# Two-layer trunk: gated FFNs, RWKV with differential attention, NSA with mLSTM

A Trainium2 kernel in Tile, and a series of changes to it. Each change is traced through the code, then its result is given.

The kernel keeps 512 tokens by 1024 features as eight feature-major tiles and runs two layers, each an FFN, a mixer and a second FFN. Wide projections split operands into a rounded high part and a residue, and TensorE sums three products into PSUM banks chosen by stream or in turn. ScalarE does lookups and copies, VectorE the elementwise work, GpSimd some memsets and sums, and DMA queues load weights into small rings. Each phase opens a pool in which a name is a tag with `self.bufs.get(name, 1)` slots; a later tile of a tag takes a slot once every access of the slot's earlier tile is done. Semaphores are derived from the recorded tile accesses, and extra no-sync edges keep lookups behind the table load they need.

## The inputs

The reference program's inputs, by name, type and shape:

~~~text
x: float32 [1, 512, 1024]
ffa_norm: float32 [2, 1024]
ffa_gate: float32 [2, 1024, 2816]
ffa_up: float32 [2, 1024, 2816]
ffa_down: float32 [2, 2816, 1024]
mix_norm: float32 [2, 1024]
ffb_norm: float32 [2, 1024]
ffb_gate: float32 [2, 1024, 2816]
ffb_up: float32 [2, 1024, 2816]
ffb_down: float32 [2, 2816, 1024]
ab_w_in: float32 [1, 1024, 3328]
ab_w_out: float32 [1, 1024, 1024]
diff_lam: float32 [1, 4, 64]
diff_subln: float32 [1, 128]
rwkv_mu: float32 [1, 1792]
rwkv_w0: float32 [1, 512]
rwkv_w2: float32 [1, 64, 512]
rwkv_a0: float32 [1, 512]
rwkv_a2: float32 [1, 64, 512]
rwkv_g2: float32 [1, 128, 512]
rwkv_kk: float32 [1, 512]
rwkv_ka: float32 [1, 512]
rwkv_rk: float32 [1, 8, 64]
rwkv_lnw: float32 [1, 512]
rwkv_lnb: float32 [1, 512]
cd_w_in: float32 [1, 1024, 2848]
cd_w_out: float32 [1, 1024, 1024]
nsa_pe_k: float32 [1, 32, 64]
nsa_w1_k: float32 [1, 2048, 256]
nsa_w2_k: float32 [1, 256, 64]
nsa_pe_v: float32 [1, 32, 64]
nsa_w1_v: float32 [1, 2048, 256]
nsa_w2_v: float32 [1, 256, 64]
mlstm_conv_w: float32 [1, 4, 512]
mlstm_conv_b: float32 [1, 512]
mlstm_ig_b: float32 [1, 4]
mlstm_fg_b: float32 [1, 4]
mlstm_norm: float32 [1, 512]
final_norm: float32 [1024]
~~~

## The kernel

This version passes the check below. Parts that the changes do not touch are left out, as marked.

~~~python
import math
from contextlib import ExitStack, contextmanager, nullcontext
import numpy as np
import concourse.bass as bass
import concourse.tile as tile
from concourse import mybir
F32 = mybir.dt.float32
FR = mybir.dt.float32r
BF = mybir.dt.bfloat16
AF = mybir.ActivationFunctionType
ALU = mybir.AluOpType
AX = mybir.AxisListType
P = 128
T = 512
NT = T // P
D = 1024
KD = D // P
DFF = 2816
NF = DFF // P
HF = NF // 2
EPS = 1e-6
NEG = -1e30
LC = 64
NCH = T // LC
EH = math.exp(-0.5)
N_CMP = 31
LEVELS = (2, 4, 8, 16)
def _rope(pos):
    inv = (10000.0 ** (-np.arange(0, 64, 2, dtype=np.float32) / 64)).astype(np.float32)
    ang = np.asarray(pos, np.float32)[:, None] * inv[None, :]
    ang = np.concatenate([ang, ang], axis=-1).astype(np.float32)
    sgn = np.concatenate([-np.ones(32, np.float32), np.ones(32, np.float32)])
    cos, sin = np.cos(ang).T, np.sin(ang).T
    return np.tile(cos, (2, 1)), np.tile(sin, (2, 1)), np.tile(sin * sgn[:, None], (2, 1))
def _pack(parts):
    cols, at = [], {}
    n = 0
    for name, a in parts:
        a = np.asarray(a, np.float32).reshape(P, -1)
        at[name] = (n, a.shape[1])
        n += a.shape[1]
        cols.append(a)
    return np.ascontiguousarray(np.concatenate(cols, axis=1)), at
def _constants():
# ... lines 45 to 55 left out
    rwkv = [
# ... lines 57 to 61 left out
        ("reset", np.tile((np.arange(T) % LC != 0), (P, 1))),
# ... lines 63 to 66 left out
    valid = np.zeros((P, NT, 32), bool)
    valid[:, :, :N_CMP] = end[None, None, :] <= tok
    nsa = [
        ("ccos", np.concatenate([ccos, np.zeros((P, 1))], axis=1)),
# ... lines 71 to 75 left out
CONST = _constants()
HALF = (slice(0, 64), slice(64, 128))
LAM0 = 0.8 - 0.6 * math.exp(-0.3 * 0)
H64 = lambda ap: ap.rearrange("p (c t) -> p c t", t=LC)
BUFS = {
    "": {"raw": 3, "wsp": 3, "tmp": 3},
    "ffn": {"xi": NT, "xn": 2, "fr": 2, "g": 2, "u": 2, "hhi": HF, "hlo": HF},
    "m0": {"rkv": 4, "wag": 2, "tr": 4, "pc": 2, "AR": 2, "Sr0": 2, "Sr1": 2, "X": 3, "Y": 2, "w1": 2, "S": 7, "Sq": 2,
           "bonus": 1, "dq": 1, "dk": 1, "sm_m": 4, "sm_e": 2, "smT": 1, "z": 4, "ss": 2, "junk": 1},
    "m1": {"mqk": 4, "og": 4, "pair": 2, "mz": 3, "pe": 2, "pe_raw": 2, "nqs": 2, "nk": 2, "nkl": 2, "nv": 2, "ce": 2, "cst": 2, "nz": 3, "ethi": 2,
           "etlo": 2, "sm_m": 2, "sm_e": 5, "mvt": 1},
}
BANKS = {"mm": 2, "s": 2, "t": 2, "ov": 1, "ms": 1}
TURNS = ("mm", "s", "t", "ov", "mm", "s", "t", "ms")
STREAMS0 = {"mm": "mm", "pi": "s", "s": "t", "pc": "ov", "py": "ms", "aux": "ms"}
STREAMS1 = {"aux": "ms", **{n: n for n in BANKS}}
AHEAD = {"inv": 200, "chain": 700}
# ... lines 93 to 96 left out
ORDER1 = [("v", 0), ("kvc", 0), ("k", 0), ("q", 0), ("q", 1), ("comp", 0), ("gates", 0), ("v", 1), ("q", 2),
          ("q", 3), ("og", 0), ("k", 1), ("nsa", 3), ("qk", 0), ("qk", 1), ("qk", 2), ("nsa", 2), ("og", 1), ("og", 2),
          ("qk", 3), ("og", 3), ("act", 0), ("val", 0), ("head", 0), ("nsa", 1), ("val", 1), ("head", 1), ("nsa", 0), ("val", 2),
          ("head", 2), ("val", 3), ("head", 3), ("outc", 0), ("outm", 0)]
OUT_LAST = ORDER1[-1][0]
SCALE_DVE = ((1, 1), (3, 1))
class Trunk:
    def __init__(self, ctx, tc, a):
        self.tc, self.nc, self.a = tc, tc.nc, a
        nc = self.nc
        pool = lambda name, bufs, **kw: ctx.enter_context(tc.tile_pool(name=name, bufs=bufs, **kw))
# ... lines 108 to 120 left out
        main = self.cp.tile([P, arr.shape[1]], F32, name="c_main")
# ... lines 122 to 124 left out
        self.eps = self.cp.tile([P, 1], F32, name="eps")
        nc.vector.memset(self.eps, EPS)
        self.identb = self.cp.tile([P, P], BF, name="identb")
        self.causal = self.cp.tile([P, 2 * P], BF, name="causal")
    @contextmanager
    def phase(self, name, streams):
        with self.tc.tile_pool(name=name, bufs=1, reuse_waits="tile") as pool:
            self.pool, self.streams, self.turn, self.bufs = pool, streams, 0, BUFS[name]
            yield pool
    def psum(self, stream="mm"):
        if isinstance(self.streams, dict):
            tag = self.streams[stream]
        elif stream == "aux":
            tag = TURNS[-1]
        else:
            tag = self.streams[self.turn % len(self.streams)]
            self.turn += 1
        return self.ps.tile([P, T], F32, name="ps", tag="ps_" + tag, bufs=BANKS[tag])
    def temp(self):
        return self.tmp.tile([P, T], F32, name="t", tag="t")
    def tile(self, name, shape=(P, T), dt=F32):
        return self.pool.tile(list(shape), dt, name=name, bufs=self.bufs.get(name, 1))
    def behind(self, ins, before):
        for b in before:
            self.tc.add_manual_dep(ins.ins, b.ins.name, mybir.DependencyInfo(
                mybir.DependencyClass.NoSync, mybir.DependencyReason.DATA), reason="table")
        return ins
    def act(self, *args, **kw):
        ins = self.nc.scalar.activation(*args, **kw)
        if self.table is not None:
            self.behind(ins, [self.table])
        self.looked_up.append(ins)
    def use_table(self, name):
        load = self.nc.scalar.preload_act_table_set(name)
        self.table = self.behind(load, self.looked_up)
        self.looked_up = []
    def log_exp_table(self):
        self.use_table("natural_log_exp_and_others")
    def load_const(self, pool, name):
        arr, at = CONST[name]
        t = pool.tile([P, arr.shape[1]], F32, name=f"c_{name}")
        self.nc.sync.dma_start(t, self.a[f"c_{name}"])
        return {k: t[:, o:o + n] for k, (o, n) in at.items()}, at
    def load_vectors(self, rows, dma):
        nc = self.nc
        total = sum(n for _, _, n in rows)
        vr = self.tile("vr", (total, P))
# ... lines 172 to 177 left out
        vecs = self.cp.tile([P, total], F32, name="vecs_" + rows[0][0])
# ... lines 179 to 183 left out
    def late_vectors(self):
# ... lines 185 to 201 left out
        ], self.nc.gpsimd.dma_start)
    def vec(self, name, i):
        return self.vecs[name][:, i:i + 1]
    def mm3(self, out, w, x, start, stop):
        mm = self.nc.tensor.matmul
        mm(out, w[0], x[0], start=start, stop=False)
        mm(out, w[0], x[1], start=False, stop=False)
        mm(out, w[1], x[0], start=False, stop=stop)
    def weights(self, srcs, shape):
        nc = self.nc
        n = shape[0] * shape[1]
        view = lambda t: t[:, :n].rearrange("p (k c) -> p k c", k=shape[0])
        raw = self.raw.tile([P, D], F32, name="wraw")
        if sum(src[1].shape[-1] * src[1].shape[0] for src in srcs) < shape[1] * P:
            nc.gpsimd.memset(raw, 0.0)
        for c, src, *r0 in srcs:
            r0 = r0[0] if r0 else 0
            nc.sync.dma_start(view(raw)[r0:r0 + src.shape[0], :, c:c + src.shape[-1]], src)
        hi = self.wsp.tile([P, D], FR, name="whi")
        lo = self.wsp.tile([P, D], FR, name="wlo")
        nc.scalar.activation(hi[:, :n], raw[:, :n], AF.Copy)
        nc.vector.tensor_sub(lo[:, :n], raw[:, :n], hi[:, :n].bitcast(F32))
        return view(hi), view(lo)
    def column_weights(self, w, *cols):
        if len(cols) == 1 and isinstance(cols[0], int):
            cols = ((0, cols[0], P),)
        return self.weights([(o, w[:, c:c + n].rearrange("(k p) c -> p k c", p=P)) for o, c, n in cols], (KD, P))
    def split_x(self, src, k, scale=None):
        nc = self.nc
        hi = self.xwp.tile([P, T], FR, name="xhi", tag="xhi")
        lo = self.xwp.tile([P, T], FR, name="xlo", tag="xlo")
        if scale is None:
            nc.scalar.activation(hi, src, AF.Copy)
            nc.vector.tensor_sub(lo, src, hi.bitcast(F32))
        else:
            nc.scalar.activation(hi, src, AF.Copy, scale=scale)
            nc.vector.scalar_tensor_tensor(lo, src, scale, hi.bitcast(F32), op0=ALU.mult, op1=ALU.subtract)
        return hi, lo
    def set_x(self, k, xt, norm=None):
        nc = self.nc
        self.x[k], self.norm_next = xt, norm is not None
        if norm is not None:
            self.xw[k] = self.split_x(xt, k, norm(k))
        self.add_square(k)
        if k == KD - 1 and norm is not None:
            self.set_rstd()
    def add_square(self, k):
        nc = self.nc
        sq = self.temp()
        nc.scalar.activation(sq, self.x[k], AF.Square)
        if k == 0:
            self.acc = sq
        else:
            (nc.gpsimd if self.norm_next and self.rstd is not None else nc.vector).tensor_add(self.acc, self.acc, sq)
    def set_rstd(self):
        nc = self.nc
        p = self.psum("aux")
        with self.tc.high_priority(-70):
            nc.tensor.matmul(p, self.ones, self.acc, start=True, stop=True)
        s = self.temp()
        self.act(s, p, AF.Sqrt, bias=self.eps, scale=1.0 / D)
        self.rstd = self.cp.tile([P, T], F32, name="rstd")
        nc.vector.reciprocal(self.rstd, s)
    def load_x(self, norm, first=()):
        nc, a = self.nc, self.a
        self.load_main(0, P)
        xs = [self.tile("xi", (P, D)) for t in range(NT)]
        nc.sync.dma_start(xs[0], a["x"][0, :P, :])
        self.load_vectors([("ffa", a["ffa_norm"].rearrange("l (r p) -> (l r) p", p=P), 16)], nc.sync.dma_start)
        for t in range(1, NT):
            nc.sync.dma_start(xs[t], a["x"][0, t * P:(t + 1) * P, :])
        ps = [self.psum("mm" if k < KD - 1 else "aux") for k in range(KD)]
        for k, p in enumerate(ps):
            for t in range(NT):
                nc.tensor.transpose(p[:, t * P:(t + 1) * P], xs[t][:, k * P:(k + 1) * P], self.ident)
        def keep(k):
            self.x[k] = self.xp.tile([P, T], F32, name="x")
            if k % 2:
                nc.vector.tensor_copy(self.x[k], ps[k])
            else:
                nc.scalar.activation(self.x[k], ps[k], AF.Copy)
        self.ready = []
        for k, p in enumerate(ps):
            self.xw[k] = self.split_x(p, k, norm(k))
            if k < len(first):
                self.ready.append(self.column_weights(first[k], 0))
                keep(k)
        for k in range(len(first), KD):
            keep(k)
    def after_load(self):
        nc = self.nc
        self.load_main(P, 4 * P)
        for k in range(KD):
            self.add_square(k)
        self.set_rstd()
        nc.vector.tensor_copy(self.identb, self.ident)
        nc.vector.memset(self.causal[:, :P], 0.0)
        nc.vector.tensor_copy(self.causal[:, P:], self.main("causal"))
        self.late_vectors()
    def ffn(self, wg, wu, wd, norm, load=None, out=None):
        nc = self.nc
        with self.phase("ffn", TURNS if load is None else TURNS[:-1]):
            if load is not None:
                self.load_x(load, (wg, wu))
            for half in range(2):
                hs = []
                for i in range(HF):
# ... lines 309 to 311 left out
                    cut = KD - 1 if ft == 0 else KD
                    for k0, k1 in ((0, cut), (cut, KD)):
                        for p, w in zip((pg, pu), ws):
                            for k in range(k0, k1):
                                self.mm3(p, (w[0][:, k], w[1][:, k]), self.xw[k], k == 0, k == KD - 1)
                    if self.rstd is None:
                        self.after_load()
                    g = self.tile("g")
                    nc.vector.tensor_mul(g, pg, self.rstd)
                    self.act(g, g, AF.Silu)
                    u = self.tile("u")
                    nc.vector.tensor_mul(u, pu, self.rstd)
                    nc.vector.tensor_mul(u, u, g)
                    hi, lo = self.tile("hhi", dt=FR), self.tile("hlo", dt=FR)
                    nc.scalar.activation(hi, u, AF.Copy)
                    nc.vector.tensor_sub(lo, u, hi.bitcast(F32))
                    hs.append((hi, lo))
                for dp in range(0, KD, 2):
                    if out is not None and half and dp == KD - 2:
                        self.last_down(wd, dp, hs, out)
                        continue
                    pd = [self.psum(), self.psum()]
                    for i0 in range(0, HF, 4):
                        n = min(4, HF - i0)
                        r0 = (half * HF + i0) * P
                        w = self.weights([(0, wd[r0:r0 + n * P, dp * P:dp * P + 256].rearrange(
                            "(k p) c -> p k c", p=P))], (n, 256))
                        for j, p in enumerate(pd):
                            for i in range(n):
                                self.mm3(p, (w[0][:, i, j * P:j * P + P], w[1][:, i, j * P:j * P + P]), hs[i0 + i],
                                         i0 + i == 0, i0 + i == HF - 1)
                    for j, p in enumerate(pd):
                        x = self.x[dp + j]
                        nc.vector.scalar_tensor_tensor(x, p, 0.5, x, op0=ALU.mult, op1=ALU.add)
                        if half:
                            self.set_x(dp + j, x, norm)
                            if out is not None:
                                self.finish_part(dp + j, range(NT))
    def last_down(self, wd, dp, hs, out):
        nc = self.nc
        ws = []
        for i0 in range(0, HF, 4):
            n = min(4, HF - i0)
            r0 = (HF + i0) * P
            ws.append(self.weights([(0, wd[r0:r0 + n * P, dp * P:dp * P + 256].rearrange("(k p) c -> p k c", p=P))], (n, 256)))
        for th in range(2):
            cols, tiles = slice(256 * th, 256 * th + 256), range(2 * th, 2 * th + 2)
            pd = [self.psum()[:, :256] for _ in range(2)]
            for i in range(HF):
                w, h = ws[i // 4], [t[:, cols] for t in hs[i]]
                for j, p in enumerate(pd):
                    self.mm3(p, (w[0][:, i % 4, j * P:j * P + P], w[1][:, i % 4, j * P:j * P + P]), h, i == 0, i == HF - 1)
            for j, p in enumerate(pd):
                x = self.x[dp + j][:, cols]
                nc.vector.scalar_tensor_tensor(x, p, 0.5, x, op0=ALU.mult, op1=ALU.add)
                sq = self.temp()[:, :256]
                nc.scalar.activation(sq, x, AF.Square)
                nc.vector.tensor_add(self.acc[:, cols], self.acc[:, cols], sq)
                self.finish_part(dp + j, tiles)
            self.finish(out, tiles)
    def project(self, *cols):
        w = self.column_weights(self.w_in, *cols)
        p = self.psum("mm")
        for k in range(KD):
            self.mm3(p, (w[0][:, k], w[1][:, k]), self.xw[k], k == 0, k == KD - 1)
        return p
    def scaled(self, name, *cols, scale=None):
        p = self.project(*cols)
        t = self.tile(name) if name else self.temp()
        if scale is None:
            self.nc.vector.tensor_mul(t, p, self.rstd)
        else:
            self.nc.vector.scalar_tensor_tensor(t, p, scale, self.rstd, op0=ALU.mult, op1=ALU.mult)
        return t
    def out_project(self, w, rows, outs, last, norm, ring=None):
        nc = self.nc
        os_, ws = [], []
        if ring:
            ohi, olo = [self.tile(ring, (P, 2, T), FR).rearrange("p a t -> p (a t)") for _ in range(2)]
        else:
            ohi = self.wsp.tile([P, D], FR, name="whi")
            olo = self.wsp.tile([P, D], FR, name="wlo")
# ... lines 394 to 401 left out
        for d in range(KD):
# ... lines 403 to 407 left out
            if last:
                self.set_x(d, x, norm)
    def out_project4(self, w, r0, rows, outs, parts, last, norm):
        nc = self.nc
        os_ = list(zip(*[sum(t, []) for t in parts]))
# ... lines 413 to 427 left out
    def rope(self, t, out):
        nc = self.nc
        sw = self.temp()
        for b in range(4):
            nc.sync.dma_start(sw[b * 32:b * 32 + 32, :], t[(b ^ 1) * 32:(b ^ 1) * 32 + 32, :])
        nc.vector.tensor_mul(sw, sw, self.trig["sin"])
        nc.vector.tensor_mul(out, t, self.trig["cos"])
        nc.vector.tensor_add(out, out, sw)
        return out
    def to_tokens(self, t, out, stream, rows=P):
        nc = self.nc
        p = self.psum(stream)
        for i in range(NT):
            nc.tensor.transpose(p[:, i * rows:(i + 1) * rows], t[:rows, i * P:(i + 1) * P], self.ident[:rows, :rows])
        nc.scalar.activation(out, p[:, :NT * rows].rearrange("p (a b) -> p a b", b=rows), AF.Copy)
        return out
    def to_columns(self, toks, stream):
        p = self.psum(stream)
        for i, t in enumerate(toks):
            self.nc.tensor.transpose(p[:, i * P:(i + 1) * P], t, self.ident)
        return p
    def softmax_rows(self, score, G, i, z):
# ... lines 450 to 460 left out
        m = self.tile("sm_m", (P, 4))
        nc.vector.tensor_reduce(m[:, :G], s[:, :G * n].rearrange("p (h t) -> p h t", t=n), AX.X, ALU.max, negate=True)
        e = self.tile("sm_e")
# ... lines 464 to 466 left out
    def transpose_rows(self, e, n, stream):
        nc = self.nc
        p = self.psum(stream)
        for j in range(n):
            nc.tensor.transpose(p[:, j * P:(j + 1) * P], e[:, j * P:(j + 1) * P], self.ident)
        t = self.tile("smT", (P, NT, P))
        nc.vector.tensor_copy(t[:, :n, :].rearrange("p a b -> p (a b)"), p[:, :n * P])
        return t
    def mix0(self, norm):
        a = self.a
        self.w_in, w_out = a["ab_w_in"][0], a["ab_w_out"][0]
        with self.phase("m0", STREAMS0):
# ... lines 479 to 482 left out
            self.dkl = [self.tile("dkl", (P, 2, T), FR)]
# ... lines 484 to 509 left out
    def shifted(self, c0, row, name):
        nc = self.nc
        p = self.project(c0)
        pr = self.tile("pr", (P, T + 1))
        nc.vector.memset(pr[:, 0:1], 0.0)
        nc.vector.tensor_mul(pr[:, 1:], p, self.rstd)
        t = self.temp()
        nc.scalar.activation(t, pr[:, :T], AF.Copy, scale=self.vec("mu", row))
        out = self.tile(name)
        nc.vector.scalar_tensor_tensor(out, pr[:, 1:], self.mu1[:, row:row + 1], t, op0=ALU.mult, op1=ALU.add)
        return out
    def rwkv_low(self):
        nc = self.nc
        self.mu1 = self.tile("mu1", (P, 14))
        nc.vector.tensor_scalar(self.mu1, self.vecs["mu"], -1.0, 1.0, op0=ALU.mult, op1=ALU.add)
        self.gneps = self.tile("gneps", (P, 2))
        nc.vector.memset(self.gneps[:, 0:1], 64e-5)
        nc.vector.memset(self.gneps[:, 1:2], 1e-12)
        wa = self.shifted(6 * T, 12, "wa")
        gl = self.shifted(6 * T + P, 13, "gl")
        self.act(wa[:64, :], wa[:64, :], AF.Tanh)
        self.act(gl, gl, AF.Sigmoid)
        return wa, gl
    def rwkv_in(self, hp):
        return {"in": [self.shifted((3 + i) * T + hp * P, 4 * i + hp, "rkv") for i in range(3)]}
    def rwkv_prep(self, hp, R, low):
# ... lines 536 to 541 left out
        wag = R["wag"] = self.tile("wag", (P, 2, P))
# ... lines 543 to 547 left out
        sig = self.tile("tr")
# ... lines 549 to 551 left out
        av = self.tile("tr")
# ... lines 553 to 555 left out
        s = self.tile("tr")
        nc.vector.tensor_tensor_scan(s, K0["reset"], sig, 0.0, ALU.mult, ALU.add)
        end = H64(s)[:, :, LC - 1:LC]
        pc = R["pc"] = self.tile("pc", (P, NCH))
        self.act(pc, end.rearrange("p c o -> p (c o)"), AF.Exp, scale=-EH)
        d = self.tile("tr")
        nc.vector.tensor_sub(H64(d), H64(s), end.to_broadcast([P, NCH, LC]))
        AR = R["AR"] = self.tile("AR", (P, NCH, P))
        BK = R["BK"] = self.tile("BK", (P, NCH, P))
# ... lines 565 to 589 left out
        bonus = R["bonus"] = self.tile("bonus")
        nc.vector.tensor_mul(bonus, p, v)
    def rwkv_inverse(self, R):
# ... lines 593 to 595 left out
        AR, BK = R["AR"], R["BK"]
# ... lines 597 to 600 left out
        for j in range(2):
            Sa.append(self.tile(f"Sa{j}", square))
            Sr.append(self.tile(f"Sr{j}", square))
# ... lines 604 to 613 left out
        A, X, Y = [self.tile(n, square) for n in "AXY"]
# ... lines 615 to 619 left out
        def products(lhs, rhs):
            p = self.psum("pi")
            for c in range(NCH):
                for h in HALF:
                    mm(p[h, c * LC:(c + 1) * LC], lhs[h, c, :], rhs[h, c, :], start=True, stop=True)
            return H64(p)
        for li in range(len(LEVELS)):
            yield
            p = products(A, X)
            W = self.tile("W", square)
            nc.vector.tensor_mul(W, p, bc(K0["lev"][:, li * LC:(li + 1) * LC]))
            p = products(Y, W)
            X2, Y2 = self.tile("X", square), self.tile("Y", square)
            nc.vector.tensor_add(X2, X, p)
            nc.vector.transpose(flat(Y2), flat(X2))
            X, Y = X2, Y2
# ... lines 636 to 638 left out
        Q = self.tile("W", square)[:, :, :32]
# ... lines 640 to 652 left out
    def rwkv_chain(self, hp, R, low):
# ... lines 654 to 659 left out
        BT = self.tile("BT", (P, NCH, P))
# ... lines 661 to 665 left out
        UV = self.tile("UV", (P, NCH, P))
        vs = self.tile("BV").rearrange("p (m o t) -> p m o t", o=2, t=LC)
# ... lines 668 to 683 left out
        BV = self.tile("BV")
        nc.scalar.activation(BV, p, AF.Copy)
        S, Ss = None, []
        for c in range(NCH):
            w1 = BV[:, c * LC:(c + 1) * LC]
            if S is not None:
# ... lines 690 to 692 left out
                w2 = self.tile("w1", (P, LC))
# ... lines 694 to 700 left out
            if c < NCH - 1:
# ... lines 702 to 704 left out
                S2 = self.tile("S", (P, LC))
# ... lines 706 to 708 left out
                else:
                    sd = self.tile("Sq", (P, LC))
# ... lines 711 to 713 left out
                S = S2
# ... lines 715 to 723 left out
        y, q = self.tile("BV"), self.tile("W", (P, NCH, LC)).rearrange("p c x -> p (c x)")
# ... lines 725 to 737 left out
        out = self.tile("ob")
        nc.vector.tensor_mul(out, p, y)
        return out
    def diff_lambda(self):
# ... lines 742 to 745 left out
        ls = self.tile("ls", (P, 2))
# ... lines 747 to 749 left out
        self.nlam = self.tile("nlam", (P, 1))
        nc.vector.tensor_sub(self.nlam, ls[:, 1:2], ls[:, 0:1])
        nc.vector.tensor_scalar(self.nlam, self.nlam, -LAM0, None, op0=ALU.add)
        self.sub8 = self.tile("sub8", (P, 1))
        nc.vector.tensor_scalar(self.sub8, self.vec("subln", 0), 1.0 - LAM0, None, op0=ALU.mult)
    def diff_in(self, h):
# ... lines 756 to 758 left out
        q = self.tile("dq", (P, 2, T), FR)
# ... lines 760 to 764 left out
        k, kl = self.tile("dk", (P, 2, T), FR), self.dkl[0]
# ... lines 766 to 769 left out
        v = self.to_tokens(self.scaled(None, 2 * T + h * P), self.tile("vtok", (P, NT, P)), "s")
        return q, k, kl, v
    def diff_attend(self, q, k, kl, v):
        nc = self.nc
        mm = nc.tensor.matmul
        on = self.tile("on", (P, NT, P))
        for i in range(NT):
            n = (i + 1) * P
            z = self.tile("z", (P, 2))
            def score(c):
                def emit(out, j, start, stop):
                    mm(out, q[:, c, i * P:n], k[:, c, :n], start=start, stop=False)
                    mm(out, q[:, c, i * P:n], kl[:, c, :n], start=False, stop=stop)
                return emit
# ... lines 784 to 793 left out
            ss = self.tile("ss", (P, 1))
            nc.scalar.activation(on[:, i, :], po[:, :P], AF.Square, accum_out=ss)
            self.act(ss, ss, AF.Ln, bias=self.eps, scale=1.0 / P)
            self.act(ss, ss, AF.Exp, scale=-0.5)
            nc.vector.tensor_scalar(on[:, i, :], po[:, :P], ss, None, op0=ALU.mult)
        p = self.to_columns([on[:, i, :] for i in range(NT)], "s")
        out = self.tile("oa")
        nc.vector.tensor_scalar(out, p, self.sub8, None, op0=ALU.mult)
        return out
    def mix1(self, norm):
        a = self.a
        self.w_in, w_out = a["cd_w_in"][0], a["cd_w_out"][0]
        with self.phase("m1", STREAMS1):
            self.k1, _ = self.load_const(self.pool, "nsa")
            self.trig, _ = self.load_const(self.pool, "rope")
            N, M = {"q": self.tile("nq", (P, 4, T))}, {}
            N["out"], N["blk"] = self.tile("oc", (P, 4, T)), self.tile("blk", (P, 4, P))
            self.nc.gpsimd.memset(N["blk"], 0.0)
            for step, i in ORDER1:
                with self.tc.high_priority(AHEAD1[step]) if AHEAD1.get(step) else nullcontext():
                    self.mix1_step(step, i, N, M, w_out, norm)
    def mix1_step(self, step, i, N, M, w_out, norm):
        if step == "gates":
            M["gates"] = self.mix1_gates()
            N["gates"] = M["gates"][0]
        elif step == "k":
            N["k", i] = self.nsa_keys(self.scaled(None, (768, 1024)[i]))
        elif step == "v":
            N["v", i] = self.nsa_values(self.scaled(None, (896, 1152)[i]))
        elif step == "q":
            self.rope(self.scaled(None, (0, 64 * i, 64), (64, 256 + 64 * i, 64), scale=0.125), N["q"][:, i, :])
        elif step == "kvc":
            self.nc.gpsimd.memset(N["out"], 0.0)
            N["c"] = self.compress([self.scaled(None, 512 + j * P) for j in range(2)], N["out"].rearrange("p a t -> p (a t)"))
        elif step == "comp":
            self.nsa_compress(N)
        elif step == "nsa":
            self.nsa_rows(N, i)
        elif step == "qk":
            M["qk", i] = self.mlstm_in(i)
        elif step == "og":
            M["og", i] = self.scaled("og", 2336 + i * P)
        elif step == "act":
            self.use_table("silu_and_others")
            for t in (M["qk", j] for j in range(4)):
                self.act(t, t, AF.Silu)
            self.use_table("sigmoid_and_others")
            for t in (M["og", j] for j in range(4)):
                self.act(t, t, AF.Sigmoid)
            self.log_exp_table()
        elif step == "val":
            M["vt", i] = self.mlstm_values(i)
        elif step == "head":
            M["om", i] = self.mlstm_head(i, M["gates"], [M["qk", j] for j in range(4)], M["vt", i], M["og", i])
        elif step == "outm":
            parts = [self.halves(self.tile("pair", (P, 2, T), FR)) for _ in range(2)], [[self.tile("mqk", dt=FR)] for _ in range(4)]
            self.out_project4(w_out, T, P, [M["om", k] for k in range(4)], parts, OUT_LAST == step, norm)
        else:
            parts = [[self.halves(self.tile(n, shape, FR)) for _ in range(2)]
                     for n, shape in (("nv", (P, NT, 2, 2, 64)), ("nk", (P, 2, T)))]
            self.out_project4(w_out, 0, 64, [N["out"][:, k] for k in range(4)], parts, OUT_LAST == step, norm)
    def halves(self, t):
        names = " ".join("abcd"[:len(t.shape) - 1])
        t = t.rearrange(f"p {names} -> p ({names})")
        return [t[:, :T], t[:, T:]]
    def mix1_gates(self):
        nc, a = self.nc, self.a
        g = self.scaled(None, (0, 1280, 24), (32, 2328, 4), (64, 2332, 4))
        bias = self.tile("gbias", (P, 1))
# ... lines 863 to 865 left out
        gt = self.to_tokens(g, self.tile("gt", (P, NT, 24)), "s", rows=24)
        li, lf = self.temp()[:4, :], self.temp()[:4, :]
        y, b = self.tile("pm", (P, T + 3))[:4, :T], self.tile("dm")[:4, :]
        m = self.tile("fm", (4, T))
# ... lines 870 to 881 left out
        ccol = self.to_tokens(li, self.tile("ccol", (P, NT, 4)), "s", rows=4)
        mcol = self.to_tokens(b, self.tile("mcol", (P, NT, 4)), "s", rows=4)
        self.act(mcol, mcol, AF.Exp, scale=-1.0)
        return gt, m, ccol, mcol
    def mlstm_in(self, i):
        nc = self.nc
        p = self.project(1304 + i * P)
        pr = self.tile("pm", (P, T + 3))
        nc.vector.memset(pr[:, :3], 0.0)
        nc.vector.tensor_mul(pr[:, 3:], p, self.rstd)
        t = self.tile("mqk")
        nc.scalar.activation(t, pr[:, :T], AF.Identity, scale=self.vec("cw", i), bias=self.vec("cb", i))
        for j in range(1, 4):
            nc.vector.scalar_tensor_tensor(t, pr[:, j:j + T], self.vec("cw", 4 * j + i), t, op0=ALU.mult, op1=ALU.add)
        return t
    def mlstm_values(self, h):
        v = self.scaled(None, 1816 + h * P)
        vt = self.tile("mvt", (P, NT, P + 1))
        self.nc.vector.memset(vt[:, :, P:], 1.0)
        self.to_tokens(v, vt[:, :, :P], "ms")
        return vt
    def mlstm_head(self, h, gates, qk, vt, og):
        nc = self.nc
        mm = nc.tensor.matmul
        _, m, ccol, mcol = gates
        rows, other = HALF[h % 2], HALF[1 - h % 2]
        q, k = qk[h // 2][rows], qk[2 + h // 2][rows]
        ks = self.tile("nqs", (P, 4, P), FR).rearrange("p h q -> p (h q)")
        qh, ql = self.tile("mqh", dt=FR), self.tile("mql", dt=FR)
        nc.scalar.activation(ks[rows], k, AF.Copy)
        nc.vector.tensor_sub(ks[other], k, ks[rows].bitcast(F32))
        for r in (rows, other):
            nc.scalar.activation(qh[r], q, AF.Copy)
            nc.vector.tensor_sub(ql[r], q, qh[rows].bitcast(F32))
        p = self.psum("ms")
        mm(p, self.ident[:4, h:h + 1].to_broadcast([4, P]), m, start=True, stop=True)
        pm = self.tile("pm", (P, T + 3))[:, :T]
        nc.scalar.activation(pm, p, AF.Copy)
        dm = self.tile("dm")
        nc.vector.tensor_sub(dm.rearrange("p (a b) -> p a b", b=P), pm.rearrange("p (a b) -> p a b", b=P),
                             self.causal_t[:, None, :].to_broadcast([P, NT, P]))
        ws = []
        for r in range(NT):
            s0 = r * P
            if r % 2 == 0:
                pair = self.tile("pair", (P, 2, T))
            w = pair[:, r % 2]
            c = ccol[:, r, h:h + 1]
            self.act(w[:, s0:s0 + P], dm[:, s0:s0 + P], AF.Exp, bias=c, scale=-1.0)
            if r < NT - 1:
                self.act(w[:, s0 + P:], pm[:, s0 + P:], AF.Exp, bias=c, scale=-1.0)
            p = self.psum("ms")
            mm(p[:, s0:], ks[:, s0:s0 + P], qh[:, s0:], start=True, stop=False)
            mm(p[:, s0:], ks[:, s0:s0 + P], ql[:, s0:], start=False, stop=True)
            nc.vector.scalar_tensor_tensor(w[:, s0:], p[:, s0:], 0.125, w[:, s0:], op0=ALU.mult, op1=ALU.mult)
            ws.append(w)
        hn = self.tile("hn", (P, NT, P))
        z = self.tile("mz", (P, 2, NT))
        for s in range(NT):
            p = self.psum("ms")
            for r in range(s + 1):
                mm(p[:, :P + 1], ws[r][:, s * P:(s + 1) * P], vt[:, r, :], start=r == 0, stop=r == s)
            zs = z[:, 0, s:s + 1]
            nc.scalar.activation(zs, p[:, P:P + 1], AF.Abs)
            nc.vector.tensor_max(zs, zs, mcol[:, s, h:h + 1])
            nc.vector.reciprocal(zs, zs)
            nc.vector.tensor_scalar(hn[:, s, :], p[:, :P], zs, None, op0=ALU.mult)
            nc.scalar.activation(p[:, :P], hn[:, s, :], AF.Square, accum_out=z[:, 1, s:s + 1])
        self.act(z[:, 1, :], z[:, 1, :], AF.Ln, bias=self.eps, scale=1.0 / P)
        self.act(z[:, 1, :], z[:, 1, :], AF.Exp, scale=-0.5)
        nc.vector.tensor_mul(hn, hn, z[:, 1, :][:, :, None].to_broadcast([P, NT, P]))
        p = self.to_columns([hn[:, s, :] for s in range(NT)], "ms")
        nc.vector.scalar_tensor_tensor(og, p, self.vec("mn", h), og, op0=ALU.mult, op1=ALU.mult)
        return og
    def compress(self, zts, buf):
        nc, a = self.nc, self.a
        zs = buf.rearrange("p (w m g n) -> p w m g n", w=2, m=16, g=2)
        w1 = []
        for w_, (zt, side) in enumerate(zip(zts, "kv")):
            z2 = self.tile("pair", (P, 2, T))
# ... lines 962 to 965 left out
            pe = self.tile("pe", (P, 16))
            pr = self.tile("pe_raw", (16, P))
# ... lines 968 to 976 left out
        for m0 in range(0, 16, 4):
            ws = []
            for w_ in range(2):
                ws.append(self.tile("nkl", (P, 2, T)).rearrange("p g t -> p (g t)").rearrange("p (m c) -> p m c", m=4))
                nc.sync.dma_start(ws[w_], w1[w_][:, m0:m0 + 4, :])
            for m in range(4):
                for w_, rows in enumerate(HALF):
                    nc.tensor.matmul(ph[rows, :2 * P], zs[:, w_, m0 + m].rearrange("p g n -> p (g n)"), ws[w_][:, m, :],
                                     start=m0 + m == 0, stop=m0 + m == 15)
        both = self.tile("hn", (P, NT, P)).rearrange("p a b -> p (a b)")
        hx, hr = both[:, :2 * P], both[:, 2 * P:]
        nc.scalar.activation(hx, ph[:, :2 * P], AF.Copy)
        nc.scalar.activation(hr, ph[:, :2 * P], AF.Square)
        nc.vector.tensor_scalar(hr, hr, 0.044715, 1.0, op0=ALU.mult, op1=ALU.add)
        nc.vector.tensor_mul(hr, hr, hx)
        nc.vector.tensor_scalar(hr, hr, -40.0, None, op0=ALU.max)
        self.act(hr, hr, AF.Exp, scale=-2.0 * math.sqrt(2.0 / math.pi))
        nc.vector.tensor_scalar(hr, hr, 1.0, None, op0=ALU.add)
        nc.vector.reciprocal(hr, hr)
        nc.vector.tensor_mul(hr, hr, hx)
        p = self.psum("ms")
        for i in range(2):
            nc.tensor.transpose(p[:, i * P:(i + 1) * P], hr[:, i * P:(i + 1) * P], self.ident)
        hid = self.tile("mvt", (P, NT, P + 1)).rearrange("p a b -> p (a b)")[:, :256].rearrange("p (i w c) -> p i w c", i=2, w=2)
        nc.vector.tensor_copy(hid.rearrange("p i w c -> p (i w c)"), p[:, :2 * P])
        return hid
    def nsa_compress(self, N):
        nc, a = self.nc, self.a
        mm = nc.tensor.matmul
        w2 = self.tile("dm").rearrange("p (i w d) -> p i w d", i=2, w=4)
        nc.sync.dma_start(w2[:, :, 0, :], a["nsa_w2_k"][0].rearrange("(i p) d -> p i d", p=P))
        nc.sync.dma_start(w2[:, :, 2, :], a["nsa_w2_v"][0].rearrange("(i p) d -> p i d", p=P))
        nc.vector.tensor_scalar(w2[:, :, 1, :32], w2[:, :, 0, 32:], -1.0, None, op0=ALU.mult)
        nc.vector.tensor_copy(w2[:, :, 1, 32:], w2[:, :, 0, :32])
        hid = N["c"][:, :, 0]
        p = self.psum("ms")
        for w_ in range(2):
            for g in range(2):
                for i in range(2):
                    mm(p[64 * g:64 * g + 64, w_ * 32:w_ * 32 + N_CMP], w2[:, i, w_, :], hid[:, i, g * 32:g * 32 + N_CMP],
                       start=i == 0, stop=i == 1)
        kcmp = self.tile("kcmp", (P, 2, N_CMP))
        nc.vector.tensor_mul(kcmp[:, 0, :], p[:, :N_CMP], self.k1["ccos"][:, :N_CMP])
        nc.vector.tensor_mul(kcmp[:, 1, :], p[:, 32:32 + N_CMP], self.k1["csin"][:, :N_CMP])
        nc.vector.tensor_add(kcmp[:, 0, :], kcmp[:, 0, :], kcmp[:, 1, :])
        hid = N["c"][:, :, 1]
        p = self.psum("ms")
        for h in range(4):
            for g in range(2):
                for i in range(2):
                    mm(p[32 * h:32 * h + N_CMP, g * 64:g * 64 + 64], hid[:, i, g * 32:g * 32 + N_CMP], w2[:, i, 2, :],
                       start=i == 0, stop=i == 1, tile_position=(0, 32 * h))
        vcmp = self.tile("vcmp", (P, 2, 2, 64), FR)
        nc.vector.memset(vcmp.bitcast(F32), 0.0)
        for h in range(4):
            r = slice(32 * h, 32 * h + N_CMP)
            self.stack_parts(vcmp[r], p[r, :P].rearrange("p (g e) -> p g e", g=2))
        N["kcmp"], N["vcmp"] = kcmp, vcmp
    def stack_parts(self, out, p):
        self.nc.scalar.activation(out[..., 0, :], p, AF.Copy)
        self.nc.vector.tensor_sub(out[..., 1, :], p, out[..., 0, :].bitcast(F32))
    def split_rows(self, p, name, shape):
        hi, lo = [self.tile(name + n, shape, FR) for n in ("hi", "lo")]
        self.nc.scalar.activation(hi, p, AF.Copy)
        self.nc.vector.tensor_sub(lo, p, hi.bitcast(F32))
        return hi, lo
    def nsa_values(self, t):
        p = self.psum("t")
        for i in range(NT):
            self.nc.tensor.transpose(p[:, i * P:(i + 1) * P], t[:, i * P:(i + 1) * P], self.ident)
        v = self.tile("nv", (P, NT, 2, 2, 64), FR)
        self.stack_parts(v, p.rearrange("p (a g d) -> p a g d", a=NT, g=2))
        return v
    def nsa_keys(self, t):
# ... lines 1051 to 1054 left out
        k, lo = self.tile("nk", (P, 2, T), FR), self.tile("nkl", (P, 2, T), FR)
# ... lines 1056 to 1062 left out
    def nsa_queries(self, N, i, g):
        nc = self.nc
        q = N["q"][HALF[g], :, i * P:(i + 1) * P]
        out = self.tile("nqs", (P, 4, P), FR)
        nc.scalar.activation(out[HALF[g]], q, AF.Copy)
        nc.vector.tensor_sub(out[HALF[1 - g]], q, out[HALF[g]].bitcast(F32))
        return out
# ... lines 1070 to 1085 left out
    def nsa_selected(self, N, b, i, g, q, po):
# ... lines 1087 to 1091 left out
        G = max(1, NT // (i + 1))
        es = []
        for h in range(0, 4, G):
            hh = 4 * g + h
            z = self.tile("nz", (P, 4))[:, :G]
            def score(out, j, start, stop):
                mm(out, q[:, h + j, :], k[:, g, :n], start=start, stop=False)
                mm(out, q[:, h + j, :], kl[:, g, :n], start=False, stop=stop)
# ... lines 1100 to 1116 left out
    def nsa_compressed(self, N, i):
# ... lines 1118 to 1122 left out
        e = self.tile("ce", (P, 8, N_CMP))
# ... lines 1124 to 1130 left out
        st = self.tile("cst", (P, 2, 8))
        nc.vector.tensor_reduce(st[:, 0, :], e, AX.X, ALU.max)
        nc.vector.tensor_sub(e, e, st[:, 0, :][:, :, None].to_broadcast([P, 8, N_CMP]))
        self.act(e, e, AF.Exp)
        nc.vector.tensor_reduce(st[:, 1, :], e, AX.X, ALU.add)
        nc.vector.reciprocal(st[:, 1, :], st[:, 1, :])
        nc.vector.tensor_mul(st[:, 1, :], st[:, 1, :], gi[:, :, 0])
        nc.vector.tensor_mul(e, e, bc(self.k1["cmul"]))
        parts = []
        for g in range(2):
            flat = blk.rearrange("p h n -> p (h n)")
            diag = bass.AP(tensor=flat.tensor, offset=flat.offset, ap=[flat.ap[0], [P + 32, 4], [1, N_CMP]])
            nc.vector.tensor_mul(diag, e[:, 4 * g:4 * g + 4],
                                 st[:, 1, 4 * g:4 * g + 4][:, :, None].to_broadcast([P, 4, N_CMP]))
            p = self.psum("t")
            for h in range(4):
                nc.tensor.transpose(p[:, h * P:(h + 1) * P], blk[:, h, :], self.ident)
            parts.append(self.split_rows(p, "et", (P, T)))
        return parts
    def finish_part(self, k, tiles):
        nc = self.nc
        if k == 0:
            self.xo = self.tile("xo", (P, NT, D))
        xn = self.tile("xn")
        cols = slice(tiles[0] * P, (tiles[-1] + 1) * P)
        nc.scalar.activation(xn[:, cols], self.x[k][:, cols], AF.Copy, scale=self.vec("fin", k))
        p = self.psum()
        for t in tiles:
            nc.tensor.transpose(p[:, t * P:(t + 1) * P], xn[:, t * P:(t + 1) * P], self.ident)
        nc.vector.tensor_copy(self.xo[:, tiles[0]:tiles[-1] + 1, k * P:(k + 1) * P],
                              p[:, cols].rearrange("p (t f) -> p t f", f=P))
    def finish(self, out, tiles):
        nc = self.nc
        p = self.psum("aux")
        n = len(tiles)
        for i, t in enumerate(tiles):
            nc.tensor.matmul(p[:, i:i + 1], self.acc[:, t * P:(t + 1) * P], self.ones[:, :1], start=True, stop=True)
        r = self.tile("fr", (P, NT))[:, :n]
        self.act(r, p[:, :n], AF.Sqrt, bias=self.eps, scale=1.0 / D)
        nc.vector.reciprocal(r, r)
        for i, t in enumerate(tiles):
            xt = self.xo[:, t, :]
            if i % 2:
                nc.scalar.activation(xt, xt, AF.Copy, scale=r[:, i:i + 1])
            else:
                nc.vector.tensor_scalar(xt, xt, r[:, i:i + 1], None, op0=ALU.mult)
            nc.sync.dma_start(out[0, t * P:(t + 1) * P, :], xt)
def tile_trunk(tc, a, out):
    with ExitStack() as ctx:
        tr = Trunk(ctx, tc, a)
        norm = lambda name, layer: (lambda k: tr.vec(name, KD * layer + k))
        for layer in range(2):
            tr.ffn(a["ffa_gate"][layer], a["ffa_up"][layer], a["ffa_down"][layer], norm("mix", layer),
                   norm("ffa", 0) if layer == 0 else None)
            (tr.mix0, tr.mix1)[layer](norm("ffb", layer))
            tr.ffn(a["ffb_gate"][layer], a["ffb_up"][layer], a["ffb_down"][layer], norm("ffa", 1) if layer == 0 else None,
                   out=out if layer == 1 else None)
_INS = ['x', 'ffa_norm', 'ffa_gate', 'ffa_up', 'ffa_down', 'mix_norm', 'ffb_norm', 'ffb_gate', 'ffb_up', 'ffb_down',
        'ab_w_in', 'ab_w_out', 'diff_lam', 'diff_subln',
# ... lines 1190 to 1192 left out
_OUTS = [((1, 512, 1024), 'float32')]
def kernel(**inputs):
# ... lines 1195 to 1202 left out
    for name, a in given.items():
        arrays[f"in_{name}_dram"] = a
        aps[name] = nc.dram_tensor(f"in_{name}_dram", a.shape, _mybir.dt.from_np(a.dtype), kind="ExternalInput").ap()
    (shape, dtype), = _OUTS
    out = nc.dram_tensor("out_0_dram", shape, _mybir.dt.from_np(np.dtype(dtype)), kind="ExternalOutput").ap()
# ... lines 1208 to 1212 left out
~~~

## The check

Each version is built for the chip and then run in the instruction-level simulator with its race detector on. The run must end, and the outputs must be finite and agree with the reference within bounds. A version can fail by a data race (a PSUM bank conflict among them), a semaphore race, a deadlock, NaN or inf, wrong values, a read of memory that it has not written, or a refusal by the build. The simulator fills memory that was never written with NaN and refuses most reads of bytes that still belong to an earlier tile. Tile gives a tile its slot at its first write; tiles of one tag take their slots in the order in which the code first writes them, while other ready work may be reordered; a deadlock over slots is found when the kernel is built.

## Change 1, to the kernel above

~~~diff
--- before.py
+++ after.py
@@ -79,11 +79,11 @@
 H64 = lambda ap: ap.rearrange("p (c t) -> p c t", t=LC)
 BUFS = {
     "": {"raw": 3, "wsp": 3, "tmp": 3},
-    "ffn": {"xi": NT, "xn": 2, "fr": 2, "g": 2, "u": 2, "hhi": HF, "hlo": HF},
+    "ffn": {"xi": NT, "xn": 2, "g": 2, "u": 2, "hhi": HF, "hlo": HF},
     "m0": {"rkv": 4, "wag": 2, "tr": 4, "pc": 2, "AR": 2, "Sr0": 2, "Sr1": 2, "X": 3, "Y": 2, "w1": 2, "S": 7, "Sq": 2,
            "bonus": 1, "dq": 1, "dk": 1, "sm_m": 4, "sm_e": 2, "smT": 1, "z": 4, "ss": 2, "junk": 1},
-    "m1": {"mqk": 4, "og": 4, "pair": 2, "mz": 3, "pe": 2, "pe_raw": 2, "nqs": 2, "nk": 2, "nkl": 2, "nv": 2, "ce": 2, "cst": 2, "nz": 3, "ethi": 2,
-           "etlo": 2, "sm_m": 2, "sm_e": 5, "mvt": 1},
+    "m1": {"mqk": 4, "og": 4, "pair": 2, "mz": 3, "nqs": 2, "nk": 2, "nkl": 2, "nv": 2, "ce": 2, "cst": 2, "nz": 3, "ethi": 2,
+           "etlo": 2, "sm_m": 2, "sm_e": 5, "mvt": 1, "hid": 3, "junk": 2},
 }
 BANKS = {"mm": 2, "s": 2, "t": 2, "ov": 1, "ms": 1}
 TURNS = ("mm", "s", "t", "ov", "mm", "s", "t", "ms")
@@ -252,11 +252,11 @@
         if k == 0:
             self.acc = sq
         else:
-            (nc.gpsimd if self.norm_next and self.rstd is not None else nc.vector).tensor_add(self.acc, self.acc, sq)
+            (nc.gpsimd if self.norm_next else nc.vector).tensor_add(self.acc, self.acc, sq)
     def set_rstd(self):
         nc = self.nc
         p = self.psum("aux")
-        with self.tc.high_priority(-70):
+        with self.tc.high_priority(-20):
             nc.tensor.matmul(p, self.ones, self.acc, start=True, stop=True)
         s = self.temp()
         self.act(s, p, AF.Sqrt, bias=self.eps, scale=1.0 / D)
@@ -276,10 +276,7 @@
                 nc.tensor.transpose(p[:, t * P:(t + 1) * P], xs[t][:, k * P:(k + 1) * P], self.ident)
         def keep(k):
             self.x[k] = self.xp.tile([P, T], F32, name="x")
-            if k % 2:
-                nc.vector.tensor_copy(self.x[k], ps[k])
-            else:
-                nc.scalar.activation(self.x[k], ps[k], AF.Copy)
+            nc.scalar.activation(self.x[k], ps[k], AF.Copy)
         self.ready = []
         for k, p in enumerate(ps):
             self.xw[k] = self.split_x(p, k, norm(k))
@@ -327,9 +324,6 @@
                     nc.vector.tensor_sub(lo, u, hi.bitcast(F32))
                     hs.append((hi, lo))
                 for dp in range(0, KD, 2):
-                    if out is not None and half and dp == KD - 2:
-                        self.last_down(wd, dp, hs, out)
-                        continue
                     pd = [self.psum(), self.psum()]
                     for i0 in range(0, HF, 4):
                         n = min(4, HF - i0)
@@ -346,29 +340,9 @@
                         if half:
                             self.set_x(dp + j, x, norm)
                             if out is not None:
-                                self.finish_part(dp + j, range(NT))
-    def last_down(self, wd, dp, hs, out):
-        nc = self.nc
-        ws = []
-        for i0 in range(0, HF, 4):
-            n = min(4, HF - i0)
-            r0 = (HF + i0) * P
-            ws.append(self.weights([(0, wd[r0:r0 + n * P, dp * P:dp * P + 256].rearrange("(k p) c -> p k c", p=P))], (n, 256)))
-        for th in range(2):
-            cols, tiles = slice(256 * th, 256 * th + 256), range(2 * th, 2 * th + 2)
-            pd = [self.psum()[:, :256] for _ in range(2)]
-            for i in range(HF):
-                w, h = ws[i // 4], [t[:, cols] for t in hs[i]]
-                for j, p in enumerate(pd):
-                    self.mm3(p, (w[0][:, i % 4, j * P:j * P + P], w[1][:, i % 4, j * P:j * P + P]), h, i == 0, i == HF - 1)
-            for j, p in enumerate(pd):
-                x = self.x[dp + j][:, cols]
-                nc.vector.scalar_tensor_tensor(x, p, 0.5, x, op0=ALU.mult, op1=ALU.add)
-                sq = self.temp()[:, :256]
-                nc.scalar.activation(sq, x, AF.Square)
-                nc.vector.tensor_add(self.acc[:, cols], self.acc[:, cols], sq)
-                self.finish_part(dp + j, tiles)
-            self.finish(out, tiles)
+                                self.finish_part(dp + j)
+            if out is not None:
+                self.finish(out)
     def project(self, *cols):
         w = self.column_weights(self.w_in, *cols)
         p = self.psum("mm")
@@ -1147,33 +1121,30 @@
                 nc.tensor.transpose(p[:, h * P:(h + 1) * P], blk[:, h, :], self.ident)
             parts.append(self.split_rows(p, "et", (P, T)))
         return parts
-    def finish_part(self, k, tiles):
+    def finish_part(self, k):
         nc = self.nc
         if k == 0:
             self.xo = self.tile("xo", (P, NT, D))
         xn = self.tile("xn")
-        cols = slice(tiles[0] * P, (tiles[-1] + 1) * P)
-        nc.scalar.activation(xn[:, cols], self.x[k][:, cols], AF.Copy, scale=self.vec("fin", k))
+        nc.scalar.activation(xn, self.x[k], AF.Copy, scale=self.vec("fin", k))
         p = self.psum()
-        for t in tiles:
+        for t in range(NT):
             nc.tensor.transpose(p[:, t * P:(t + 1) * P], xn[:, t * P:(t + 1) * P], self.ident)
-        nc.vector.tensor_copy(self.xo[:, tiles[0]:tiles[-1] + 1, k * P:(k + 1) * P],
-                              p[:, cols].rearrange("p (t f) -> p t f", f=P))
-    def finish(self, out, tiles):
+        nc.vector.tensor_copy(self.xo[:, :, k * P:(k + 1) * P], p.rearrange("p (t f) -> p t f", t=NT))
+    def finish(self, out):
         nc = self.nc
         p = self.psum("aux")
-        n = len(tiles)
-        for i, t in enumerate(tiles):
-            nc.tensor.matmul(p[:, i:i + 1], self.acc[:, t * P:(t + 1) * P], self.ones[:, :1], start=True, stop=True)
-        r = self.tile("fr", (P, NT))[:, :n]
-        self.act(r, p[:, :n], AF.Sqrt, bias=self.eps, scale=1.0 / D)
+        for t in range(NT):
+            nc.tensor.matmul(p[:, t:t + 1], self.acc[:, t * P:(t + 1) * P], self.ones[:, :1], start=True, stop=True)
+        r = self.tile("fr", (P, NT))
+        self.act(r, p[:, :NT], AF.Sqrt, bias=self.eps, scale=1.0 / D)
         nc.vector.reciprocal(r, r)
-        for i, t in enumerate(tiles):
+        for t in range(NT):
             xt = self.xo[:, t, :]
-            if i % 2:
-                nc.scalar.activation(xt, xt, AF.Copy, scale=r[:, i:i + 1])
+            if t == 2:
+                nc.scalar.activation(xt, xt, AF.Copy, scale=r[:, t:t + 1])
             else:
-                nc.vector.tensor_scalar(xt, xt, r[:, i:i + 1], None, op0=ALU.mult)
+                nc.vector.tensor_scalar(xt, xt, r[:, t:t + 1], None, op0=ALU.mult)
             nc.sync.dma_start(out[0, t * P:(t + 1) * P, :], xt)
 def tile_trunk(tc, a, out):
     with ExitStack() as ctx:
~~~

This change drops last_down so that the final dp pair takes the common path, runs finish_part and finish over all four token tiles at once, widens the GpSimd condition in add_square, and edits priorities and buffer counts. Two things are to be checked: whether self.acc holds all eight squares when finish's matmuls read it, and whether single pe and pe_raw slots let both passes of compress's loop proceed.

In the last FFN `norm` is `None`, so `set_x` clears `self.norm_next` and calls `add_square(k)`. At k = 0 the square becomes `self.acc`; at k = 1 to 7 `nc.vector` adds into it. `for dp in range(0, KD, 2)` with j = 0, 1 now reaches k = 6 and 7 as well, and `self.finish(out)` stands after both halves. Its four matmuls read that one tile, so their read-after-write dependency puts them behind all eight squares. Elsewhere GpSimd may add: both operands come from `temp()`, which `rope` fills by DMA and which is therefore SBUF; the Trainium skill's PSUM page bars both DMA and GpSimd from PSUM.

Without their `BUFS` entries, `"pe"` and `"pe_raw"` get one slot each. Each pass of the loop calls `self.tile` once per name and rebinds `pe` and `pr`. After the loop the printed code uses `w1[w_][:, m0:m0 + 4, :]`, whose DMA fills 4 × 256 columns, and `ph[rows, :2 * P]`, 256 columns wide; neither can be a (128, 16) or (16, 128) tile. Pass 0's accesses end on their own, the slot frees, and pass 1 writes.

Verdict: it passes the check.

Result: the version passed the check.

## Change 2, on top of change 1

~~~diff
--- before.py
+++ after.py
@@ -82,8 +82,8 @@
     "ffn": {"xi": NT, "xn": 2, "g": 2, "u": 2, "hhi": HF, "hlo": HF},
     "m0": {"rkv": 4, "wag": 2, "tr": 4, "pc": 2, "AR": 2, "Sr0": 2, "Sr1": 2, "X": 3, "Y": 2, "w1": 2, "S": 7, "Sq": 2,
            "bonus": 1, "dq": 1, "dk": 1, "sm_m": 4, "sm_e": 2, "smT": 1, "z": 4, "ss": 2, "junk": 1},
-    "m1": {"mqk": 4, "og": 4, "pair": 2, "mz": 3, "nqs": 2, "nk": 2, "nkl": 2, "nv": 2, "ce": 2, "cst": 2, "nz": 3, "ethi": 2,
-           "etlo": 2, "sm_m": 2, "sm_e": 5, "mvt": 1, "hid": 3, "junk": 2},
+    "m1": {"mqk": 4, "og": 4, "pair": 2, "mz": 3, "pe": 2, "pe_raw": 2, "nqs": 2, "nk": 2, "nkl": 2, "nv": 2, "ce": 2, "cst": 2, "nz": 3, "ethi": 2,
+           "etlo": 2, "sm_m": 2, "sm_e": 5, "mvt": 1, "junk": 2},
 }
 BANKS = {"mm": 2, "s": 2, "t": 2, "ov": 1, "ms": 1}
 TURNS = ("mm", "s", "t", "ov", "mm", "s", "t", "ms")
@@ -878,15 +878,8 @@
         nc = self.nc
         mm = nc.tensor.matmul
         _, m, ccol, mcol = gates
-        rows, other = HALF[h % 2], HALF[1 - h % 2]
+        rows = HALF[h % 2]
         q, k = qk[h // 2][rows], qk[2 + h // 2][rows]
-        ks = self.tile("nqs", (P, 4, P), FR).rearrange("p h q -> p (h q)")
-        qh, ql = self.tile("mqh", dt=FR), self.tile("mql", dt=FR)
-        nc.scalar.activation(ks[rows], k, AF.Copy)
-        nc.vector.tensor_sub(ks[other], k, ks[rows].bitcast(F32))
-        for r in (rows, other):
-            nc.scalar.activation(qh[r], q, AF.Copy)
-            nc.vector.tensor_sub(ql[r], q, qh[rows].bitcast(F32))
         p = self.psum("ms")
         mm(p, self.ident[:4, h:h + 1].to_broadcast([4, P]), m, start=True, stop=True)
         pm = self.tile("pm", (P, T + 3))[:, :T]
@@ -905,8 +898,7 @@
             if r < NT - 1:
                 self.act(w[:, s0 + P:], pm[:, s0 + P:], AF.Exp, bias=c, scale=-1.0)
             p = self.psum("ms")
-            mm(p[:, s0:], ks[:, s0:s0 + P], qh[:, s0:], start=True, stop=False)
-            mm(p[:, s0:], ks[:, s0:s0 + P], ql[:, s0:], start=False, stop=True)
+            mm(p[:, s0:], k[:, s0:s0 + P], q[:, s0:], start=True, stop=True)
             nc.vector.scalar_tensor_tensor(w[:, s0:], p[:, s0:], 0.125, w[:, s0:], op0=ALU.mult, op1=ALU.mult)
             ws.append(w)
         hn = self.tile("hn", (P, NT, P))
@@ -920,7 +912,8 @@
             nc.vector.tensor_max(zs, zs, mcol[:, s, h:h + 1])
             nc.vector.reciprocal(zs, zs)
             nc.vector.tensor_scalar(hn[:, s, :], p[:, :P], zs, None, op0=ALU.mult)
-            nc.scalar.activation(p[:, :P], hn[:, s, :], AF.Square, accum_out=z[:, 1, s:s + 1])
+            junk = self.tile("junk", (P, P))
+            nc.scalar.activation(junk, hn[:, s, :], AF.Square, accum_out=z[:, 1, s:s + 1])
         self.act(z[:, 1, :], z[:, 1, :], AF.Ln, bias=self.eps, scale=1.0 / P)
         self.act(z[:, 1, :], z[:, 1, :], AF.Exp, scale=-0.5)
         nc.vector.tensor_mul(hn, hn, z[:, 1, :][:, :, None].to_broadcast([P, NT, P]))
@@ -971,13 +964,13 @@
         p = self.psum("ms")
         for i in range(2):
             nc.tensor.transpose(p[:, i * P:(i + 1) * P], hr[:, i * P:(i + 1) * P], self.ident)
-        hid = self.tile("mvt", (P, NT, P + 1)).rearrange("p a b -> p (a b)")[:, :256].rearrange("p (i w c) -> p i w c", i=2, w=2)
+        hid = self.tile("hid", (P, 2, 2, 64))
         nc.vector.tensor_copy(hid.rearrange("p i w c -> p (i w c)"), p[:, :2 * P])
         return hid
     def nsa_compress(self, N):
         nc, a = self.nc, self.a
         mm = nc.tensor.matmul
-        w2 = self.tile("dm").rearrange("p (i w d) -> p i w d", i=2, w=4)
+        w2 = self.tile("w2", (P, 2, 3, 64))
         nc.sync.dma_start(w2[:, :, 0, :], a["nsa_w2_k"][0].rearrange("(i p) d -> p i d", p=P))
         nc.sync.dma_start(w2[:, :, 2, :], a["nsa_w2_v"][0].rearrange("(i p) d -> p i d", p=P))
         nc.vector.tensor_scalar(w2[:, :, 1, :32], w2[:, :, 0, 32:], -1.0, None, op0=ALU.mult)
~~~

This change makes mlstm_head multiply k and q directly instead of split ks, qh and ql, sends the squares to a junk tile, and gives hid and w2 tiles of their own. Two things are to be checked: whether k and q are fully written on the same partitions for every head's matmul, and whether the new hid and w2 shapes cover every element that nsa_compress reads.

`mlstm_in` writes each `"mqk"` tile over all 128 partitions and 512 columns, and the `"act"` step applies Silu in place to all four; `ORDER1` puts `("act", 0)` before `("head", 0)`. For head h, `q` and `k` both take `[rows]` with `rows = HALF[h % 2]`, so both cover partitions 0 to 63 or both 64 to 127, in F32. One matmul with `start=True, stop=True` contracts the 64 features whole. Its output has 512 − s0 columns, within the one bank of 512 fp32 that the Trainium skill's PSUM page allows. The `junk` tile only receives the squares; `accum_out` fills `z[:, 1, s:s + 1]` for all four s.

The new `hid` has 2 × 2 × 64 = 256 columns, and `tensor_copy` fills all 256 from two 128-column transposes. Reads reach `g * 32 + N_CMP` = 63 of 64. The new `w2` has indices 0 to 2: DMAs fill 0 and 2, and two 32-column VectorE writes fill 1. The matmuls read `w_` = 0, 1 and the literal 2. `hid` and `w2` are each allocated once, so one slot serves each.

Verdict: it passes the check.

Result: the version passed the check.

## Change 3, on top of change 2

~~~diff
--- before.py
+++ after.py
@@ -980,7 +980,7 @@
         for w_ in range(2):
             for g in range(2):
                 for i in range(2):
-                    mm(p[64 * g:64 * g + 64, w_ * 32:w_ * 32 + N_CMP], w2[:, i, w_, :], hid[:, i, g * 32:g * 32 + N_CMP],
+                    mm(p[64 * g:64 * g + 64, w_ * 32:w_ * 32 + N_CMP], w2[:, i, w_, :], hid[:, i, g * N_CMP:(g + 1) * N_CMP],
                        start=i == 0, stop=i == 1)
         kcmp = self.tile("kcmp", (P, 2, N_CMP))
         nc.vector.tensor_mul(kcmp[:, 0, :], p[:, :N_CMP], self.k1["ccos"][:, :N_CMP])
~~~

This change makes the first matmul group of nsa_compress start group g's columns of hid at g * N_CMP instead of g * 32. Two things are to be checked: whether the columns read for each g are the ones where compress placed that group's blocks, and whether every column of hid in the new range has been written with finite values.

`compress` views its buffer as `"p (w m g n) -> p w m g n"` with w = 2, m = 16, g = 2; 2048 columns leave n = 32. The stationary operand is `zs[:, w_, m0 + m]` flattened as `(g n)`, so block n of group g lands on partition 64·w + 32·g + n of `ph`. The transposes of `hr` turn that partition into a column, and `hid` holds it at c = 32·g + n. Group 1 thus begins at column 32, with `N_CMP` = 31 blocks and one spare column, 31, behind group 0. The changed slice takes columns 0 to 30 for g = 0, as it should, but 31 to 61 for g = 1. Entry 0 is group 0's spare column, and entry j is block j − 1 of group 1.

All of columns 31 to 61 are written, because `tensor_copy` fills all 256, so no unwritten byte is read. The values are what is wrong. Rows 64 to 127 of `kcmp` are multiplied by `ccos` and `csin` of block j while holding block j − 1, and `vcmp` still reads from `g * 32`. Group 1's compressed keys are off by one block against their rotations and values.

Verdict: it gives wrong values.

Result: the version gave wrong values.

~~~text
output 0 (1, 512, 1024): relative error 4.575e-01 (under 2e-2 is asked for); farthest at (0, 185, 322): 16.623416900634766 for -11.187826156616211
~~~

## Change 4, to the kernel above

~~~diff
--- before.py
+++ after.py
@@ -910,7 +910,7 @@
         qh, ql = self.tile("mqh", dt=FR), self.tile("mql", dt=FR)
         nc.scalar.activation(ks[rows], k, AF.Copy)
         nc.vector.tensor_sub(ks[other], k, ks[rows].bitcast(F32))
-        for r in (rows, other):
+        for r in HALF:
             nc.scalar.activation(qh[r], q, AF.Copy)
             nc.vector.tensor_sub(ql[r], q, qh[rows].bitcast(F32))
         p = self.psum("ms")
~~~

This change makes the loop in mlstm_head that fills qh and ql visit the halves in the fixed order of HALF rather than rows first. Two things are to be checked: whether both halves of qh and ql are complete before the matmuls read them, and whether qh[rows] is written before each tensor_sub that reads it, for even and odd h.

After the loop, both halves of `qh` and of `ql` have been written for either parity: `HALF` holds two slices of 64 partitions and each trip writes `qh[r]` and `ql[r]`. The matmuls come later and read the same tiles, so their dependencies cover every write.

Inside a trip, `nc.vector.tensor_sub(ql[r], q, qh[rows].bitcast(F32))` reads `qh[rows]` whatever r is. For even h, `rows` is `HALF[0]`, the first r, so the activation has just written it. For odd h, `rows` is `HALF[1]`. At h = 1 the first trip writes `qh[0:64]`, which gives the new `"mqh"` tile its slot, and then subtracts `qh[64:128]`, which this tile writes only in the second trip. The tag has one slot, so those bytes still belong to head 0's `qh`. The simulator refuses this read of `mqh`. A chip would go on and leave in `ql[0:64]` head 1's q minus head 0's rounded q, a wrong term that multiplies the residue rows `ks[other]`.

Verdict: it reads memory that it has not written, or goes out of bounds.

Result: the version read memory that it had not written, or went out of bounds.

~~~text
RuntimeError: Attempt to read data for sbuf tensor mqh_13616 (id: 1932) accessed memory that's potentially conflicting with
  - mqh_13217 (line 146, 
~~~
